# A change to a kernel

A Trainium2 kernel in raw Bass. Each change is traced through the code before it is run; then its result is given, and at the end why.

## The inputs

From the reference program:

~~~python
D_MODEL = 1024
BATCH = 1
SEQ = 512
DEPTH = 1
SSM_EXPAND = 2
D_INNER = SSM_EXPAND * D_MODEL
SSM_HEAD_DIM = 64
SSM_HEADS = D_INNER // SSM_HEAD_DIM
SSM_GROUPS = 8
SSM_HPG = SSM_HEADS // SSM_GROUPS
SSM_STATE = 128
SSM_CONV = 4
SSM_CHUNK = 128
SSM_XBC = D_INNER + 2 * SSM_GROUPS * SSM_STATE
ATT_HEAD_DIM = 64
ATT_HEADS = D_MODEL // ATT_HEAD_DIM
ATT_KV_GROUPS = 4
ATT_HPG = ATT_HEADS // ATT_KV_GROUPS
D_ATT = ATT_HEADS * ATT_HEAD_DIM
CMP_LEN = 32
CMP_STRIDE = 16
CMP_HIDDEN = 256
SEL_BLOCK = 64
SEL_TOPK = 16
WINDOW = 512
Q_BLOCK = 128
ROPE_THETA = 500000.0
ROPE_DIM = ATT_HEAD_DIM // 4
MLP_HIDDEN = 4 * D_MODEL
NORM_EPS = 1e-6
NEG = -1e30
BIG = 1e30
SPLIT_SIZES = (D_INNER, SSM_XBC, SSM_HEADS, D_ATT, 6 * ATT_KV_GROUPS * ATT_HEAD_DIM, 3 * ATT_HEADS, 2 * D_MODEL)
SPLIT_POINTS = tuple(int(v) for v in np.cumsum(SPLIT_SIZES)[:-1])
IN_COLS = sum(SPLIT_SIZES)
kernel_name = 'hybrid_ssd_nsa_gated_block'
~~~

The reference program's inputs, by name, type and shape:

~~~text
x: float32 [1, 512, 1024]
positions: int32 [1, 512]
g_norm_mix: float32 [1, 1024]
w_in: float32 [1, 1024, 10832]
conv_w: float32 [1, 4, 4096]
conv_b: float32 [1, 4096]
dt_bias: float32 [1, 32]
a_log: float32 [1, 32]
d_skip: float32 [1, 32]
g_ssm_norm: float32 [1, 2048]
w_ssm_branch: float32 [1, 2048, 1024]
cmp_pe_k: float32 [1, 32, 64]
cmp_pe_v: float32 [1, 32, 64]
w_cmp_k1: float32 [1, 2048, 256]
w_cmp_k2: float32 [1, 256, 64]
w_cmp_v1: float32 [1, 2048, 256]
w_cmp_v2: float32 [1, 256, 64]
w_attn_branch: float32 [1, 1024, 1024]
w_o: float32 [1, 1024, 1024]
g_norm_mlp: float32 [1, 1024]
w_up: float32 [1, 1024, 4096]
w_down: float32 [1, 4096, 1024]
g_norm_final: float32 [1024]
~~~

## The kernel

This version passes the check below. Parts that the changes do not touch are left out, as marked.

~~~python
from contextlib import ExitStack
import numpy as np
import concourse.bass as bass
from concourse import mybir
F32 = mybir.dt.float32
F32R = mybir.dt.float32r
BF16 = mybir.dt.bfloat16
I32 = mybir.dt.int32
ALU = mybir.AluOpType
ACT = mybir.ActivationFunctionType
AX = mybir.AxisListType
P = 128
S = 512
D = 1024
KT = D // P
NC = S // P
D_INNER = 2048
HEADS = 32
GROUPS = 8
# ... lines 20 to 23 left out
HD = 64
A_HEADS = 16
KVG = 4
# ... lines 27 to 39 left out
C_AG = C_KV + 6 * KVG * HD
C_MIX = C_AG + 3 * A_HEADS
# ... lines 42 to 44 left out
U_SSM = U_Q + 8
U_MIX = U_SSM + 6 * GROUPS
# ... lines 47 to 90 left out
        self.before, self.per = self.n, per
# ... lines 92 to 95 left out
def build(nc, a, out):
    ctx = ExitStack()
    with ctx:
# ... lines 99 to 102 left out
        def sb(name, shape, dt=F32, offset=None):
            size = 4 if dt in (F32, F32R, I32) else 2
            nbytes = (int(np.prod(shape[1:])) * size + 31) // 32 * 32
            where = at[0] if offset is None else offset
            if offset is None:
                at[0] += nbytes
            assert where + nbytes <= 229344, (name, where + nbytes)
            return nc.alloc_sbuf_tensor_at(name, list(shape), dt, offset=where)
# ... lines 111 to 117 left out
        mean_ssm = sb("mean_ssm", [P, P])
# ... lines 119 to 121 left out
        eps_col = sb("eps_col", [P, 8])
# ... lines 123 to 129 left out
        raw = [sb(f"raw{i}", [P, KT * P]) for i in range(2)]
        whi = [sb(f"whi{i}", [P, KT * P], F32R) for i in range(2)]
        wlo = [sb(f"wlo{i}", [P, KT * P], F32R) for i in range(2)]
        h_hi = sb("h_hi", [P, KT, S], F32R)
        h_lo = sb("h_lo", [P, KT, S], F32R)
        o_hi = sb("o_hi", [P, KT, S], F32R)
        o_lo = sb("o_lo", [P, KT, S], F32R)
        region = at[0]
        x_sb = sb("x_sb", [P, NC, D])
        xn = sb("xn", [P, NC, D])
        sq_junk = sb("sq_junk", [P, D])
# ... lines 141 to 147 left out
        kcx = sb("kcx", [P, 2, KVG, S])
        kT = sb("kT", [P, 2, 2, S])
        vtok = sb("vtok", [P, 2, NC, KVG * HD])
        assert at[0] <= region + 2 * 4 * NC * D
        at[0] = region + 2 * 4 * NC * D + 4 * D + 8 * 4 * S + 3 * 4 * S
        w1c = sb("w1c", [P, 2, 16, CMP_HID], offset=at[0] - 0)
        at[0] += 32768
        w2c = sb("w2c", [P, 2, 2, 2, HD])
# ... lines 156 to 160 left out
        cs = sb("cs", [P, 2, NC, 4, 32], offset=rt_at)
        vtmp = sb("vtmp", [P, 2, S])
        cmp_end = at[0]
        at[0] = region + 2 * 4 * NC * D
# ... lines 165 to 171 stand in the diff
        assert at[0] <= region + 2 * 4 * NC * D + 4 * D + 8 * 4 * S
        at[0] = region + 2 * 4 * NC * D + 4 * D + 8 * 4 * S + 3 * 4 * S
        q_s = sb("q_s", [P, 4, S])
        q_r = sb("q_r", [P, 4, S])
# ... lines 176 to 183 left out
        assert at[0] <= region + 2 * 4 * NC * D + 4 * D + 8 * 4 * S + 3 * 4 * S + 32768
        at[0] = region
        y_hi = sb("y_hi", [P, 2 * KT, S], F32R)
        y_lo = sb("y_lo", [P, 2 * KT, S], F32R)
        after_y = at[0]
        grp = sb("grp", [P, 6, S])
        xdt = sb("xdt", [P, NC, HPG * HD])
        xdd_at = at[0]
        xdd = sb("xdd", [P, NC - 1, HPG * HD])
# ... lines 193 to 197 left out
        prev = sb("prev", [P, NC - 1, HPG * HD])
        dtab = sb("dtab", [P, NC - 1, HPG * HD])
# ... lines 200 to 202 left out
        sq = xdt[:].rearrange("p (j c) n -> p j (c n)", j=2)
        rs = btok[:].rearrange("p c n -> p (c n)")
        at[0] = after_y
        m_hi = sb("m_hi", [P, KT, S], F32R)
        m_lo = sb("m_lo", [P, KT, S], F32R)
        sig = sb("sig", [P, 2, S])
        mt = sb("mt", [P, 2, S])
# ... lines 210 to 221 left out
        V_CW, V_CB, V_GMIX, V_GSSM, V_GMLP, V_PE, V_D = 0, 128, 160, 168, 184, 192, 224
        bank = [ctx.enter_context(nc.psum_tensor(f"bank{i}", [P, 512], F32)) for i in range(8)]
# ... lines 224 to 226 left out
        unit_done = sem("unit_done")
# ... lines 228 to 271 left out
        hid_zeroed = sem("hid_zeroed")
        hidr_ready = sem("hidr_ready")
        kvc_summed = sem("kvc_summed")
        kvc_ready = sem("kvc_ready")
# ... lines 276 to 278 left out
        cs_ready = sem("cs_ready")
        cs_read = sem("cs_read")
# ... lines 281 to 316 left out
        eo_ready = sem("eo_ready")
# ... lines 318 to 321 left out
        yln_ready = sem("yln_ready")
# ... lines 323 to 325 left out
        ylo_ready = sem("ylo_ready")
        ssm_steps = sem("ssm_steps")
        mix_sig = sem("mix_sig")
        mix_sum = sem("mix_sum")
        mix_part = sem("mix_part")
        mhi_ready = sem("mhi_ready")
        mlo_ready = sem("mlo_ready")
# ... lines 333 to 350 left out
        w_in = a["w_in"][0]
        def columns(weight, row0, col, width=P):
# ... lines 353 to 357 left out
        def _(sp):
# ... lines 359 to 376 left out
            sp.dma_start(pos_i[:], a["positions"].to_broadcast([P, S])).then_inc(small_loaded, 16)
# ... lines 378 to 382 left out
            load(0, 0, columns(w_in, 0, C_DT))
            load(1, 1, columns(w_in, 0, C_AG))
            for j in range(12):
                load(U_KV + j, j % 2, columns(w_in, 0, C_KV + P * j))
                if j == 1:
                    for i, name in enumerate(("w_cmp_k1", "w_cmp_v1")):
                        sp.dma_start(w1c[:, i], a[name][0].rearrange("(j p) n -> p j n", p=P)).then_inc(cmpw_loaded, 16)
                    for i, name in enumerate(("w_cmp_k2", "w_cmp_v2")):
                        for e in range(2):
                            sp.dma_start(w2c[:, i, :, e, :],
                                         a[name][0].rearrange("(j p) n -> p j n", p=P)).then_inc(cmpw_loaded, 16)
            with sp.Fori(0, 2) as rr:
                for j in range(4):
# ... lines 396 to 398 left out
                    dst = raw[j % 2][:].rearrange("p (k e n) -> p k e n", k=KT, e=2)
                    for e in range(2):
                        head = rr * 2 + ((2 * pp + e) * R + r2)
                        sp.dma_start(dst[:, :, e, :], columns(w_in, 0, head * HD + C_Q, HD)).then_inc(raw_loaded[j % 2], 16)
            with sp.Fori(1, GROUPS + 1) as after:
                for j, (width, col) in enumerate(((256, C_XS), (256, C_XS + P), (P, C_B), (P, C_C),
                                                  (256, C_Z), (256, C_Z + P))):
                    load(after * 6 + (U_SSM - 6 + j), j % 2, columns(w_in, 0, after * width + (col - width)))
# ... lines 407 to 415 stand in the diff
                return weight[bass.ds(row, 2 * P), half * 512:(half + 1) * 512].rearrange("(k p) n -> p k n", p=P)
            for j in range(8):
                load(U_WO + j, j % 2, rows(a["w_o"][0], (j % 4) * 2 * P, j // 4))
                if j == 2:
                    sp.wait_ge(unit_done, U_WO)
                    sp.dma_start(x1[:], a["x"][0].rearrange("(c p) n -> p c n", p=P)).then_inc(x1_loaded, 16)
            with sp.Fori(0, 4) as q:
                for j in range(8):
                    load(q * 16 + (U_MLP + j), j % 2, columns(a["w_up"][0], 0, q * D + j * P))
                for j in range(8):
                    load(q * 16 + (U_MLP + 8 + j), j % 2, rows(a["w_down"][0], q * D + (j % 4) * 2 * P, j // 4))
            sp.wait_ge(unit_done, U_MLP)
            sp.dma_start(gfin[:], a["g_norm_final"].rearrange("(a n) -> a n", a=1).to_broadcast([P, D])).then_inc(gfin_loaded, 16)
# ... lines 429 to 436 left out
        MIX_LANDED = SSM_LANDED + 16 * 3 * GROUPS
# ... lines 438 to 441 left out
        def _(pool):
            nc.gpsimd.memset(ones[:], 1.0).then_inc(ones_set, 1)
            nc.gpsimd.memset(mean_ssm[:], GROUPS / D_INNER).then_inc(ones_set, 1)
            nc.gpsimd.memset(eps_col[:], EPS).then_inc(ones_set, 1)
            with pool.Fori(0, UNITS // 2) as pair:
# ... lines 447 to 451 left out
        def _(act):
            def split(u, slot, landed):
                act.wait_ge(raw_loaded[slot], landed)
                if not (isinstance(u, int) and u < 2):
                    act.wait_ge(unit_done, u - 1)
# ... lines 457 to 478 left out
            act.wait_ge(unit_done, 1)
# ... lines 480 to 485 left out
            nc.scalar.activation(dtw[:, 4, :], dtw[:, 3, :], ACT.Ln).then_inc(dt_log, 1)
            split(3, 1, loaded(3))
            nc.scalar.activation(ag[:], bank[1][0:48, :], ACT.Sigmoid).then_inc(unit_read[1], 1)
            for j in range(12):
# ... lines 490 to 495 left out
                if kind in (3, 5):
                    b = kind // 4
                    act.wait_ge(unit_done, u + 1)
# ... lines 499 to 509 left out
                if j in (6, 10):
                    i = j // 10
                    act.wait_ge(hid_summed, i + 1)
                    act.wait_ge(hid_zeroed, 1)
# ... lines 514 to 516 left out
            with act.Fori(0, 2) as rr:
                for j in range(4):
                    act.wait_ge(unit_done, rr * 4 + (U_Q + j + 1))
                    act.wait_ge(raw_loaded[j % 2], rr * 64 + (KV_LANDED + 64) if j < 2 else rr * 48 + (KV_LANDED + 96))
                    nc.scalar.activation(whi[j % 2][:], raw[j % 2][:], ACT.Copy).then_inc(whi_ready, 1)
                    nc.scalar.activation(q_s[:, j, :], bank[j % 2][:], ACT.Copy,
                                         scale=float(HD) ** -0.5).then_inc(q_copied, 1)
# ... lines 524 to 526 left out
                def exp(n):
# ... lines 528 to 531 left out
                    nc.scalar.activation(prob[n % 3][:, 0:w], score_bank(n)[:, 0:w], ACT.Exp,
                                         bias=nmax[:, n % 4:n % 4 + 1],
                                         accum_out=esum[:, n % 4:n % 4 + 1]).then_inc(exp_ready, 1)
                def high_out(g4):
                    i, g = divmod(g4, KVG)
                    act.wait_ge(pv_done, rr * 64 + (4 * g4 + 4))
                    nc.scalar.activation(o_hi[:, bass.ds(rr + 2 * g, 1), i * P:(i + 1) * P],
# ... lines 539 to 560 left out
                    if n % 4 == 1 and n > 4:
                        high_out(n // 4 - 1)
                high_out(15)
            def split_next(landed, done, slot):
# ... lines 565 to 573 stand in the diff
                    act.wait_ge(yn_ready, g * 2 + (j + 1))
                    nc.scalar.activation(y_hi[:, bass.ds(g * 2 + j, 1), :], yt[:, j:j + 1, :], ACT.Copy).then_inc(yhi_ready, 1)
            def group(g, first):
                def arrive(j):
# ... lines 578 to 580 left out
                def conv_first(j):
                    nc.scalar.activation(grp[:, j, :], bank[j % 2][:], ACT.Identity,
                                         scale=vt[:, bass.ds(tile_of(j) + (V_CW + 3 * 32), 1)],
                                         bias=vt[:, bass.ds(tile_of(j) + V_CB, 1)]).then_inc(conv_begun, 1)
# ... lines 585 to 593 left out
                if not first:
                    norm_tail(g - 1)
# ... lines 596 to 608 left out
                for j in range(2):
                    act.wait_ge(eo_summed, g * 2 + (j + 1))
                    nc.scalar.activation(eo[:, j, :], bank[6 + j][:, P:S], ACT.Exp).then_inc(eo_ready, 1)
                for j in range(2):
                    act.wait_ge(y_gated, g * 2 + (j + 1))
                    nc.scalar.activation(sq[:, j, :], yt[:, j, :], ACT.Square).then_inc(ysq_ready, 1)
# ... lines 615 to 631 stand in the diff
                act.wait_ge(ready, count)
                for c in range(NC):
                    if c:
                        act.wait_ge(n2_sumsq[i], c)
# ... lines 636 to 640 left out
            for k in range(KT):
                act.wait_ge(xn2_turned, k + 1)
                nc.scalar.activation(h_hi[:, k, :], bank[k % 4][:], ACT.Copy,
# ... lines 644 to 656 left out
            with act.Fori(0, 3) as q:
# ... lines 658 to 661 left out
        def _(dve):
# ... lines 663 to 667 left out
            def norm_rstd(src, dst, gate_sem):
                dve.wait_ge(gate_sem, NC)
                V.tensor_scalar(stat[:, 4:8], stat[:, 0:4], 1.0 / D, EPS, ALU.mult, ALU.add).then_inc(ms_ready, 1)
# ... lines 671 to 674 left out
            for c in range(NC):
                V.tensor_scalar(xn[:, c, :], x_sb[:, c, :], stat[:, 12 + c:13 + c], None,
                                ALU.mult).then_inc(xn_ready, 1)
# ... lines 678 to 680 left out
            for k in range(KT):
                dve.wait_ge(hhi_ready, k + 1)
                V.scalar_tensor_tensor(h_lo[:, k, :], bank[3 + k % 4][:], vt[:, V_GMIX + k:V_GMIX + k + 1],
                                       h_hi[:, k, :].bitcast(F32), ALU.mult, ALU.subtract).then_inc(hlo_ready, 1)
# ... lines 685 to 694 left out
            for n, part in enumerate((PI_A, PI_B, PI_C)):
                step.wait()
                step(V.scalar_tensor_tensor(rt[:, n % 2, :], rt[:, 2, :], -part, rt[:, 1 - n % 2, :],
                                            ALU.mult, ALU.add))
            step.wait()
            step(V.tensor_scalar(rt[:, 1, :], rt[:, 0, :], np.pi / 2, None, ALU.add))
# ... lines 701 to 703 left out
            step(V.scalar_tensor_tensor(rt[:, 1, :], rt[:, 2, :], -TWO_PI, rt[:, 1, :], ALU.mult, ALU.add))
# ... lines 705 to 707 left out
            V.tensor_scalar(ropeS[:], ropeS[:], cst[:, K_F + 1:K_F + 2], None, ALU.mult).then_inc(rope_ready, 1)
            dve.wait_ge(unit_done, 1)
            V.tensor_scalar(dtw[:, 0, :], bank[0][0:HEADS, :], small[:, 0:1], None, ALU.add).then_inc(unit_read[0], 1)
            dve.wait_ge(unit_read[0], 1)
            V.scalar_tensor_tensor(dtw[:, 1, :], dtw[:, 0, :], -1.0, dtw[:, 0, :],
                                   ALU.mult, ALU.min).then_inc(dt_neg, 1)
            dve.wait_ge(dt_exp, 2)
            V.tensor_scalar(dtw[:, 3, :], dtw[:, 2, :], 1.0, None, ALU.add).then_inc(dt_one, 1)
# ... lines 716 to 720 left out
            step(V.tensor_tensor(dtw[:, 5, :], dtw[:, 5, :], dtw[:, 6, :], ALU.add))
            dve.wait_ge(dt_log, 1)
            step(V.tensor_tensor(dtw[:, 7, :], dtw[:, 4, :], dtw[:, 6, :], ALU.add))
# ... lines 724 to 726 left out
            step(V.tensor_tensor(dtw[:, 7, :], dtw[:, 7, :], dtw[:, 3, :], ALU.mult))
            step.wait()
            step(V.tensor_tensor(dtw[:, 7, :], dtw[:, 7, :], dtw[:, 2, :], ALU.mult))
            step.wait()
            V.scalar_tensor_tensor(dtw[:, 1, :], dtw[:, 0, :], 0.0, dtw[:, 7, :], ALU.max, ALU.add).then_inc(dt_ready, 1)
            dve.wait_ge(dt_ready, 1)
            V.tensor_scalar(dtw[:, 4, :], dtw[:, 1, :], small[:, 2:3], -1.0, ALU.mult, ALU.mult).then_inc(dt_ready, 1)
# ... lines 734 to 740 stand in the diff
                    V.tensor_scalar(blk[:, jj, 0:KVG * CMP].rearrange("p (g k) -> p g k", g=KVG),
                                    kcx[:, i, :, 2 * jj:2 * jj + 16 * (CMP - 1) + 1:16],
                                    vt[:, V_PE + 16 * i + jj:V_PE + 16 * i + jj + 1], None,
                                    ALU.add).then_inc(blk_ready, 1)
            for j in range(12):
                u = U_KV + j
                kind, pp = divmod(j, 2)
                if kind < 2:
                    dve.wait_ge(unit_done, u + 1)
                    for e in range(2):
                        src = bank[u % 2][e * HD:(e + 1) * HD, :]
                        step(V.tensor_copy(kcx[0:HD, kind, 2 * pp + e, :], src))
                        ins = V.tensor_copy(kcx[HD:P, kind, 2 * pp + e, 0:S - 1], src[:, 1:S])
# ... lines 754 to 757 left out
                elif kind in (2, 4):
                    b = kind // 4
                    dve.wait_ge(unit_done, u + 1)
# ... lines 761 to 767 left out
                    step(V.tensor_tensor(rtmp[:], bank[6 + pp][:], ropeS[:], ALU.mult))
                    step(V.tensor_tensor(kT[:, b, pp, :], kT[:, b, pp, :], ropeC[:], ALU.mult))
                    step.wait()
                    V.tensor_tensor(kT[:, b, pp, :], kT[:, b, pp, :], rtmp[:], ALU.add).then_inc(k_ready, 1)
# ... lines 772 to 777 left out
                if j == 4:
                    dve.wait_ge(dec_ready, 1)
                    step(V.tensor_tensor(dd[:], dtT[:, 0], decs[:, 0], ALU.mult))
                    V.tensor_copy(stri_r[:], stri).then_inc(dta_split, 1)
                    V.tensor_copy(dta_parts[:, 0], dtT[:, 1]).then_inc(dta_split, 1)
                    dve.wait_ge(dta_split, 2)
                    V.tensor_tensor(dta_parts[:, 1], dtT[:, 1], dta_parts[:, 0].bitcast(F32),
# ... lines 785 to 795 stand in the diff
                    V.tensor_copy(hidr[:].rearrange("p h g e k -> p (h g) e k"),
                                  hv.unsqueeze(2).to_broadcast([P, 8, 4, 32])).then_inc(hidr_ready, 1)
                    step(V.tensor_scalar(cbias[:], cmask, -1.0, -NEG, ALU.add, ALU.mult))
            dve.wait_ge(kvc_summed, 2)
            V.tensor_copy(vc[:].rearrange("p g d -> p (g d)"), bank[3][:, 0:256]).then_inc(kvc_ready, 1)
            step.wait()
            with dve.Fori(0, 2) as rr:
                step.loop(rr, 4 * 2 + 4 * 5 + 64)
                for j in range(4):
                    dve.wait_ge(q_swapped, rr * 4 + (j + 1))
                    if j:
                        dve.wait_ge(q_ready, rr * 4 + j)
                    step(V.tensor_tensor(rtmp[:], bank[6 + j % 2][:], ropeS[:], ALU.mult))
                    step(V.tensor_tensor(q_r[:, j, :], q_s[:, j, :], ropeC[:], ALU.mult))
# ... lines 810 to 825 stand in the diff
                    step.wait()
                    V.tensor_tensor(cp[:, 0].rearrange("p (e h) k -> p e h k", e=2), cs[:, :, i],
                                    cst8[:, 3, :].rearrange("p (e h) -> p e h", e=2).unsqueeze(3).to_broadcast([P, 2, 4, 32]),
                                    ALU.subtract).then_inc(cs_centred, 1)
                def cmp_probs(i):
                    dve.wait_ge(cs_exp, rr * NC + (i + 1))
                    step(V.tensor_reduce(cst8[:, 0, :], cp[:, 1], AX.X, ALU.add))
                    step(V.tensor_tensor(cp[:, 0], cp[:, 1], cmask[:, i, :].unsqueeze(1).to_broadcast([P, 8, 32]),
                                         ALU.mult))
# ... lines 835 to 838 left out
                    step(V.tensor_tensor(cst8[:, 2, :].rearrange("p (e m r) -> p e m r", e=2, m=2),
                                         cst8[:, 1, :].rearrange("p (e m r) -> p e m r", e=2, m=2), gates, ALU.mult))
                    step.wait()
                    V.tensor_tensor(cp[:, 2], cp[:, 0], cst8[:, 2, :].unsqueeze(2).to_broadcast([P, 8, 32]),
                                    ALU.mult).then_inc(cp_ready, 1)
# ... lines 844 to 848 left out
                def scale_probs(n):
# ... lines 850 to 855 left out
                    V.tensor_scalar(prob[n % 3][:, 0:w], prob[n % 3][:, 0:w], rsum[:, n % 4:n % 4 + 1],
                                    gate[:, i, bass.ds(rr * 2 + (16 * (br + 1) + g * R + r2), 1)],
                                    ALU.mult, ALU.mult).then_inc(prob_ready, 1)
                def low_out(g4):
                    i, g = divmod(g4, KVG)
                    dve.wait_ge(ohi_ready, rr * 16 + (g4 + 1))
                    where = (slice(None), bass.ds(rr + 2 * g, 1), slice(i * P, (i + 1) * P))
                    V.tensor_tensor(o_lo[where], bank[6 + g % 2][:, 0:P].unsqueeze(1), o_hi[where].bitcast(F32),
# ... lines 864 to 882 left out
            def norm_tail(g):
                dve.wait_ge(y_gated, g * 2 + 2)
                dve.wait_ge(yrs_ready, g + 1)
                for j in range(2):
                    V.scalar_tensor_tensor(yt[:, j, :], yt[:, j, :], vt[:, bass.ds(g * 2 + (V_GSSM + j), 1)], rs,
                                           ALU.mult, ALU.mult).then_inc(yn_ready, 1)
                for j in range(2):
                    where = bass.ds(g * 2 + j, 1)
                    dve.wait_ge(yhi_ready, g * 2 + (j + 1))
                    dve.wait_ge(yn_ready, g * 2 + (j + 1))
                    V.tensor_tensor(y_lo[:, where, :], yt[:, j:j + 1, :], y_hi[:, where, :].bitcast(F32),
                                    ALU.subtract).then_inc(ylo_ready, 1)
            steps = Steps(dve, ssm_steps)
            dve.wait_ge(dta_split, 3)
            def group(g, first):
                steps.n, steps.base = 0, g * 8
                heads = bass.ds(g * HPG, HPG)
                V.tensor_copy(dtab[:].rearrange("p c (h d) -> p c h d", h=HPG),
                              dtT[:, 1, 1:NC, heads].unsqueeze(3).to_broadcast([P, NC - 1, HPG, HD])).then_inc(dtab_ready, 1)
                def seg_operand(c):
                    if c or not first:
                        dve.wait_ge(seg_summed, g * 4 + c)
                    for part, to in enumerate((seg_hi, seg_lo)):
                        V.tensor_tensor(to[:], tri.unsqueeze(1).to_broadcast([P, HPG, P]),
                                        dta_parts[:, part, c, heads].bitcast(F32).unsqueeze(2).to_broadcast([P, HPG, P]),
                                        ALU.mult).then_inc(segr_ready, 1)
# ... lines 909 to 928 left out
                for n in range(2):
                    dve.wait_ge(x_turned, g * 2 + (n + 1))
                    src = bank[2 + n][:].rearrange("p (c h d) -> p c h d", c=2, h=HPG)
                    V.tensor_tensor(xdt[:, 2 * n:2 * n + 2].rearrange("p c (h d) -> p c h d", h=HPG), src,
                                    dtT[:, 0, 2 * n:2 * n + 2, heads].unsqueeze(3).to_broadcast([P, 2, HPG, HD]),
                                    ALU.mult).then_inc(xdt_ready, 1)
                    w = 2 - n
                    V.tensor_tensor(xdd[:, 2 * n:2 * n + w].rearrange("p c (h d) -> p c h d", h=HPG), src[:, 0:w],
                                    dd[:, 2 * n:2 * n + w, heads].unsqueeze(3).to_broadcast([P, w, HPG, HD]),
                                    ALU.mult).then_inc(xdd_ready, 1)
                dve.wait_ge(cb_done, g + 1)
                V.tensor_tensor(cbm[:], bank[5][:].rearrange("p (c l) -> p c l", c=NC),
                                tri.unsqueeze(1).to_broadcast([P, NC, P]), ALU.mult).then_inc(cbm_ready, 1)
                dve.wait_ge(cbm_ready, g + 1)
                for c in range(NC):
                    dve.wait_ge(dec_exp, g * 4 + (c + 1))
                    V.tensor_tensor(mdec[:, c], mdec[:, c], cbm[:, c, :].unsqueeze(1).to_broadcast([P, HPG, P]),
                                    ALU.mult).then_inc(mdec_ready, 1)
                dve.wait_ge(st_done, g + 1)
                V.tensor_copy(prev[:, 0, :], bank[4][:, 0:256]).then_inc(prev_ready, 1)
                for c in range(1, NC - 1):
                    dve.wait_ge(prev_ready, g * 3 + c)
                    steps(V.tensor_tensor(prev[:, c, :].rearrange("p (h d) -> p h d", h=HPG),
                                          prev[:, c - 1, :].rearrange("p (h d) -> p h d", h=HPG),
                                          decs[:, 1, c, heads].unsqueeze(2).to_broadcast([P, HPG, HD]), ALU.mult))
                    steps.wait()
                    V.tensor_tensor(prev[:, c, :], prev[:, c, :], bank[4 + c // 2][:, (c % 2) * 256:(c % 2) * 256 + 256],
                                    ALU.add).then_inc(prev_ready, 1)
                for j in range(2):
                    dve.wait_ge(yd_done, g * 2 + (j + 1))
                    steps(V.scalar_tensor_tensor(yt[:, j, :], grp[:, j, :], vt[:, bass.ds(g * 2 + (V_D + j), 1)],
                                                 bank[2 + j][:], ALU.mult, ALU.add))
                for j in range(2):
                    dve.wait_ge(eo_ready, g * 2 + (j + 1))
                    dve.wait_ge(yo_done, g * 2 + (j + 1))
                    steps(V.tensor_tensor(eo[:, j, :], bank[4 + j][:, P:S], eo[:, j, :], ALU.mult))
                    steps.wait()
                    steps(V.tensor_tensor(yt[:, j, P:S], yt[:, j, P:S], eo[:, j, :], ALU.add))
                    dve.wait_ge(unit_read[j], g + Z_READ)
                    steps.wait()
                    V.tensor_tensor(yt[:, j, :], yt[:, j, :], grp[:, 4 + j, :], ALU.mult).then_inc(y_gated, 1)
                assert steps.n == 8
# ... lines 971 to 985 stand in the diff
                    dve.wait_ge(mhi_ready, m * 2 + (t + 1))
                    V.tensor_tensor(m_lo[:, where, :], mt[:, 0:1, :], m_hi[:, where, :].bitcast(F32),
                                    ALU.subtract).then_inc(mlo_ready, 1)
            dve.wait_ge(x1_loaded, 16)
            for half in range(2):
                dve.wait_ge(unit_done, U_WO + 4 * half + 4)
                for c in range(NC):
                    cols = slice(half * 512, half * 512 + 512)
                    V.tensor_tensor(x1[:, c, cols], bank[4 * half + c][:], x1[:, c, cols], ALU.add).then_inc(x1_ready, 1)
            def norm_rstd2(i):
                dve.wait_ge(n2_sumsq[i], NC)
                V.tensor_scalar(stat2[:, i, 4:8], stat2[:, i, 0:4], 1.0 / D, EPS, ALU.mult, ALU.add).then_inc(n2_ms[i], 1)
# ... lines 998 to 1001 left out
            for c in range(NC):
                V.tensor_scalar(xn2[:, c, :], x1[:, c, :], stat2[:, 0, 12 + c:13 + c], None, ALU.mult).then_inc(xn2_ready, 1)
            for k in range(KT):
                dve.wait_ge(h2hi_ready, k + 1)
                V.scalar_tensor_tensor(h_lo[:, k, :], bank[k % 4][:], vt[:, V_GMLP + k:V_GMLP + k + 1],
                                       h_hi[:, k, :].bitcast(F32), ALU.mult, ALU.subtract).then_inc(h2lo_ready, 1)
            dve.sem_inc(down_added, 4)
            with dve.Fori(0, 4) as q:
                for j in range(9):
                    if j < 8:
# ... lines 1012 to 1014 left out
                        V.tensor_tensor(uf[:, j % 2, :], rel[:, j % 2, :], rel[:, j % 2, :], ALU.mult).then_inc(uf_ready, 1)
# ... lines 1016 to 1019 left out
                for half in range(2):
                    cols = slice(half * 512, half * 512 + 512)
                    for c in (2, 3, 0, 1):
                        dve.wait_ge(unit_done, q * 16 + (U_MLP + 8 + 4 * half + 4))
                        V.tensor_tensor(x1[:, c, cols], bank[4 * (1 - half) + c][:], x1[:, c, cols],
                                        ALU.add).then_inc(down_added, 1)
            norm_rstd2(1)
            dve.wait_ge(gfin_loaded, 16)
            for c in range(NC):
                V.scalar_tensor_tensor(xn2[:, c, :], x1[:, c, :], stat2[:, 1, 12 + c:13 + c], gfin[:],
                                       ALU.mult, ALU.mult).then_inc(out_ready, 1)
        @block.tensor
        def _(pe):
            T = nc.tensor
            def unit(u, slot, read=None):
# ... lines 1035 to 1045 left out
                mm.then_inc(unit_done, 1)
# ... lines 1047 to 1061 left out
            pe.wait_ge(hlo_ready, KT)
            unit(0, 0)
            unit(1, 1)
            def swap(src, bank_to, signal):
                T.matmul(bank_to[:], perm, src, start=True, stop=True).then_inc(signal, 1)
# ... lines 1067 to 1080 left out
            def hidden(i):
# ... lines 1082 to 1084 left out
                for half in range(2):
                    for jj in range(16):
                        if half == 0:
                            pe.wait_ge(blk_ready, 16 * i + jj + 1)
                        mm = T.matmul(bank[2 + i][:, half * P:(half + 1) * P].rearrange("p (g k) -> p g k", k=32)[:, :, 0:CMP],
                                      w1c[:, i, jj, half * P:(half + 1) * P],
                                      blk[:, jj, 0:KVG * CMP].rearrange("p (g k) -> p g k", k=CMP),
                                      start=(jj == 0), stop=(jj == 15))
                mm.then_inc(hid_summed, 1)
            for j in range(12):
                u = U_KV + j
                unit(u, u % 2, u // 2)
                if j == 1:
                    pe.wait_ge(dt_ready, 2)
                    pe.wait_ge(vec_ready, 1)
                    for i, row in enumerate((1, 4)):
                        for c in range(NC):
                            n = (i * NC + c) * HEADS
                            mm = T.transpose(bank[2][:, n:n + HEADS], dtw[:, row, c * P:(c + 1) * P],
                                             ident[0:HEADS, 0:HEADS])
                    mm.then_inc(dt_turned, 1)
                if j == 2:
                    pe.wait_ge(unit_read[1], 1)
                    for c in range(NC):
                        mm = T.transpose(bank[4][:, c * 48:(c + 1) * 48], ag[:, c * P:(c + 1) * P],
# ... lines 1110 to 1114 left out
                    T.matmul(bank[3][:, 0:P], stri, dta, start=True, stop=True)
                    T.matmul(bank[3][:, P:2 * P], ones[:], dta, start=True, stop=True).then_inc(dec_summed, 1)
# ... lines 1117 to 1122 left out
                if j == 7:
                    pe.wait_ge(hid_ready, 1)
                    for half in range(2):
                        mm = T.matmul(bank[2][:, 0:P], w2c[:, 0, half].rearrange("p e d -> p (e d)"),
                                      hid[:, 0, half].rearrange("p g k -> p (g k)"), start=(half == 0), stop=(half == 1))
                    mm.then_inc(kvc_summed, 1)
                if j == 11:
# ... lines 1130 to 1137 stand in the diff
            pe.wait_ge(v_ready, 4)
            with pe.Fori(0, 2) as rr:
                for j in range(4):
                    u = rr * 4 + (U_Q + j)
# ... lines 1142 to 1147 left out
                    if j:
                        if j == 3:
                            pe.wait_ge(q_ready, rr * 4 + 1)
                        pe.wait_ge(q_copied, rr * 4 + j)
                        swap(q_s[:, j - 1, :], bank[6 + (j - 1) % 2], q_swapped)
                pe.wait_ge(q_ready, rr * 4 + 2)
# ... lines 1154 to 1168 stand in the diff
                        pe.wait_ge(pcT_ready, rr * NC + i)
                    for t in range(2):
                        mm = T.transpose(bank[0][:, t * P:(t + 1) * P],
                                         cp[:, 2, 4 * t:4 * t + 4, :].rearrange("p h k -> p (h k)"), ident)
                    mm.then_inc(cp_turned, 1)
                def scores(n):
# ... lines 1175 to 1177 left out
                    rows = slice(e * HD, (e + 1) * HD)
# ... lines 1179 to 1181 left out
                    T.matmul(to[:, 0:(i + 1) * P], q_r[rows, 2 * pp + r2, i * P:(i + 1) * P],
                             kT[rows, br, pp, 0:(i + 1) * P], start=True, stop=True)
                    T.matmul(to[:, i * P:(i + 1) * P], ident_bf[:], causal_bf[:],
                             start=False, stop=True, skip_group_check=True).then_inc(s_ready, 1)
                def turn(n):
# ... lines 1187 to 1189 left out
                    for t in range(n // 16 + 1):
                        mm = T.transpose(bank[4 + n % 2][:, t * P:(t + 1) * P], prob[n % 3][:, t * P:(t + 1) * P], ident)
                    mm.then_inc(prob_turned, 1)
                def weigh(n):
                    i, b = divmod(n, 16)
                    g, r2, br = b // 4, b // 2 % 2, b % 2
                    to = bank[6 + g % 2][r2 * HD:(r2 + 1) * HD, 0:P]
                    if b % 4 == 0 and n >= 8:
                        pe.wait_ge(olo_ready, rr * 16 + (n // 4 - 1))
                    if br == 1:
                        pe.wait_ge(pcT_ready, rr * NC + (i + 1))
                        t, m = g % 2, g // 2 * 2 + r2
                        rows = slice(32 * m, 32 * m + 32)
                        T.matmul(to, vc[rows, g, :], pcT[i % 2][rows, t, :], start=False, stop=False)
                    pe.wait_ge(pT_ready, rr * 64 + (n + 1))
                    for t in range(i + 1):
                        mm = T.matmul(to, vtok[:, br, t, g * HD:(g + 1) * HD], pT[n % 2][:, t * P:(t + 1) * P],
                                      start=(br == 0 and t == 0), stop=(br == 1 and t == i))
                    mm.then_inc(pv_done, 1)
                cmp_scores()
                pe.wait_ge(q_ready, rr * 4 + 4)
# ... lines 1211 to 1217 stand in the diff
                    turn(n)
                    if n:
                        weigh(n - 1)
                    if n == 1:
                        cmp_turn(0)
                    if n % 16 == 11 and n < 48:
# ... lines 1224 to 1233 stand in the diff
                    if j < 2:
                        pe.wait_ge(unit_read[j], g + Z_READ - 1)
                    else:
                        pe.wait_ge(conv_summed, g * 4 + (j - 1))
                    unit(g * 6 + (U_SSM + j), j % 2)
                def seg(c):
# ... lines 1240 to 1242 left out
                    elif not first:
                        pe.wait_ge(eo_ready, g * 2 - 1 + c)
                    for part in (seg_hi, seg_lo):
                        mm = T.matmul(bank[6 + c % 2][:], stri_r[:], part[:].rearrange("p h l -> p (h l)"),
# ... lines 1247 to 1250 left out
                if not first:
                    norm_sum(g - 1)
# ... lines 1253 to 1256 left out
                if not first:
                    pe.wait_ge(yrs_ready, g)
                pe.wait_ge(conv_ready, g * 4 + 2)
                for n in range(2):
                    for c in range(2 * n, 2 * n + 2):
                        for j in range(2):
                            mm = T.transpose(bank[2 + n][:, (c % 2) * 256 + j * P:(c % 2) * 256 + (j + 1) * P],
# ... lines 1264 to 1266 left out
                for c in range(NC):
                    mm = T.transpose(bank[4][:, c * P:(c + 1) * P], grp[:, 2, c * P:(c + 1) * P], ident)
                mm.then_inc(b_turned, 1)
                pe.wait_ge(conv_ready, g * 4 + 4)
                for c in range(NC):
                    tok = slice(c * P, (c + 1) * P)
                    mm = T.matmul(bank[5][:, tok], grp[:, 2, tok], grp[:, 3, tok], start=True, stop=True)
# ... lines 1274 to 1278 left out
                for c in range(NC - 1):
                    mm = T.matmul(bank[4 + c // 2][:, (c % 2) * 256:(c % 2) * 256 + 256], btok[:, c, :], xdd[:, c, :],
# ... lines 1281 to 1283 left out
                for j in range(2):
                    for c in range(NC):
                        for e in range(2):
                            h = 2 * j + e
                            mm = T.matmul(bank[2 + j][e * HD:(e + 1) * HD, c * P:(c + 1) * P],
                                          xdt[:, c, h * HD:(h + 1) * HD], mdec[:, c, h, :], start=True, stop=True)
                    mm.then_inc(yd_done, 1)
                for j in range(2):
                    for c in range(1, NC):
                        mm = T.matmul(bank[6 + j][:, c * P:(c + 1) * P], dtab[:, c - 1, j * P:(j + 1) * P], tri,
# ... lines 1294 to 1296 left out
                for j in range(2):
                    for c in range(1, NC):
                        mm = T.matmul(bank[4 + j][:, c * P:(c + 1) * P], prev[:, c - 1, j * P:(j + 1) * P],
                                      grp[:, 3, c * P:(c + 1) * P], start=True, stop=True)
                    mm.then_inc(yo_done, 1)
# ... lines 1302 to 1308 stand in the diff
                    for n, part in enumerate((hi, lo)):
                        T.matmul(to[:], whi[slot][:, k * P:(k + 1) * P], part[:, k0 + k, :],
                                 start=(start and k == 0 and n == 0), stop=False)
                pe.wait_ge(wlo_ready, u + 1)
                for k in range(KT):
                    mm = T.matmul(to[:], wlo[slot][:, k * P:(k + 1) * P], hi[:, k0 + k, :],
                                  start=False, stop=(stop and k == KT - 1))
                mm.then_inc(unit_done, 1)
            def product_rows(u, slot, banks, hi, lo, k0, start, stop):
                pe.wait_ge(whi_ready, u + 1)
                for c in range(NC):
                    tok = slice(c * P, (c + 1) * P)
                    for k in range(2):
                        for n, part in enumerate((hi, lo)):
                            T.matmul(banks[c][:], part[:, k0 + k, tok], whi[slot][:, k * 512:(k + 1) * 512],
                                     start=(start and k == 0 and n == 0), stop=False)
                pe.wait_ge(wlo_ready, u + 1)
                for c in range(NC):
                    tok = slice(c * P, (c + 1) * P)
                    for k in range(2):
# ... lines 1329 to 1349 stand in the diff
                if k == 0:
                    pe.wait_ge(xn2_ready, NC)
                if k >= 4:
                    pe.wait_ge(h2lo_ready, k - 3)
                for c in range(NC):
                    mm = T.transpose(bank[k % 4][:, c * P:(c + 1) * P], xn2[:, c, k * P:(k + 1) * P], ident)
                mm.then_inc(xn2_turned, 1)
            pe.wait_ge(h2lo_ready, KT)
            with pe.Fori(0, 4) as q:
                for j in range(8):
# ... lines 1360 to 1363 left out
                    product(q * 16 + (U_MLP + j), j % 2, bank[2 + j % 2], h_hi, h_lo, 0, True, True)
                for j in range(8):
                    half, kb = divmod(j, 4)
                    if kb == 0 and half == 1:
                        pe.wait_ge(relu_ready, q * 8 + 8)
                        pe.wait_ge(down_added, q * 8 + 4)
                    pe.wait_ge(ulo_ready, q * 8 + (2 * kb + 2))
                    mm = product_rows(q * 16 + (U_MLP + 8 + j), j % 2, bank[4 * (1 - half):4 * (1 - half) + 4],
                                      u_hi, u_lo, 2 * kb, kb == 0, kb == 3)
                    mm.then_inc(unit_done, 1)
def kernel(**inputs):
# ... lines 1375 to 1385 left out
    out = nc.dram_tensor("out", (1, S, D), F32, kind="ExternalOutput").ap()
# ... lines 1387 to 1389 left out
~~~

## The check

Each version is built for the chip and then run in the instruction-level simulator with its race detector on. The run must end, and the outputs must be finite and agree with the reference within bounds. A version can fail by a data race, a semaphore race, a deadlock, NaN or inf, wrong values, a read of memory that it has not written, or a refusal by the build. The simulator fills memory that was never written with NaN and refuses most reads of bytes that still belong to an earlier tile.

## Change 1, to the kernel above

~~~diff
--- before.py
+++ after.py
@@ -165,7 +165,7 @@
         blk = sb("blk", [P, 16, P])
         hid = sb("hid", [P, 2, 2, KVG, 32])
         hidr = sb("hidr", [P, 2, KVG, 4, 32])
-        kc = sb("kc", [P, 2, P])
+        kc = sb("kc", [P, KVG, 32])
         vc = sb("vc", [P, KVG, HD])
         cbias = sb("cbias", [P, NC, 32])
         rtmp = sb("rtmp", [P, S])
@@ -407,9 +407,9 @@
             with sp.Fori(0, 4) as m:
                 for t in range(2):
                     col = m * 256 + t * P
-                    for i, (weight, row0, c0) in enumerate(((a["w_ssm_branch"][0], 0, 0), (a["w_ssm_branch"][0], D, 0),
-                                                            (w_in, 0, C_MIX), (a["w_attn_branch"][0], 0, 0),
-                                                            (w_in, 0, C_MIX + D))):
+                    for i, (weight, row0, c0) in enumerate(((w_in, 0, C_MIX), (w_in, 0, C_MIX + D),
+                                                            (a["w_attn_branch"][0], 0, 0),
+                                                            (a["w_ssm_branch"][0], 0, 0), (a["w_ssm_branch"][0], D, 0))):
                         j = 5 * t + i
                         load(m * 10 + (U_MIX + j), j % 2, columns(weight, row0, col + c0))
             def rows(weight, row, half):
@@ -565,9 +565,9 @@
                 act.wait_ge(unit_done, done)
                 act.wait_ge(raw_loaded[slot], landed)
                 nc.scalar.activation(whi[slot][:], raw[slot][:], ACT.Copy).then_inc(whi_ready, 1)
-            def norm_tail(g):
+            def norm_tail(g, sums=2):
                 act.wait_ge(yms_done, g + 1)
-                nc.scalar.activation(rs, bank[2][:], ACT.Ln, bias=eps_col[:, 0:1]).then_inc(yln_ready, 1)
+                nc.scalar.activation(rs, bank[sums][:], ACT.Ln, bias=eps_col[:, 0:1]).then_inc(yln_ready, 1)
                 act.wait_ge(yln_ready, g + 1)
                 nc.scalar.activation(rs, rs, ACT.Exp, scale=-0.5).then_inc(yrs_ready, 1)
                 for j in range(2):
@@ -615,17 +615,20 @@
             group(0, first=True)
             with act.Fori(1, GROUPS) as g:
                 group(g, first=False)
-            norm_tail(GROUPS - 1)
-            with act.Fori(0, 4) as m:
+            def mix(m, first):
                 for t in range(2):
                     for i in range(5):
                         j = 5 * t + i
                         split_next(m * 80 + (MIX_LANDED + 16 * (j // 2 + 1)), m * 10 + (U_MIX + j + 1), j % 2)
-                        if i in (2, 4):
-                            nc.scalar.activation(sig[:, i // 2 - 1, :], bank[4 * t + (1 if i == 2 else 3)][:],
-                                                 ACT.Sigmoid).then_inc(mix_sig, 1)
+                        if i < 2:
+                            nc.scalar.activation(sig[:, i, :], bank[4 * t + i][:], ACT.Sigmoid).then_inc(mix_sig, 1)
+                        if first and j == 1:
+                            norm_tail(GROUPS - 1, sums=6)
                     act.wait_ge(mix_sum, m * 2 + (t + 1))
                     nc.scalar.activation(m_hi[:, bass.ds(m * 2 + t, 1), :], mt[:, 0:1, :], ACT.Copy).then_inc(mhi_ready, 1)
+            mix(0, first=True)
+            with act.Fori(1, 4) as m:
+                mix(m, first=False)
             for j in range(8):
                 split_next(WO_LANDED + 16 * (j // 2 + 1), U_WO + j + 1, j % 2)
             def norm_squares2(i, ready, count):
@@ -734,7 +737,6 @@
             def blocks(i):
                 if i == 0:
                     V.memset(hid[:], 0.0).then_inc(hid_zeroed, 1)
-                    V.memset(kc[:], 0.0).then_inc(hid_zeroed, 1)
                 else:
                     dve.wait_ge(hid_summed, 1)
                 for jj in range(16):
@@ -785,11 +787,7 @@
                                     ALU.subtract).then_inc(dta_split, 1)
                 if j == 8:
                     dve.wait_ge(kvc_summed, 1)
-                    dve.wait_ge(hid_zeroed, 2)
-                    for e in range(2):
-                        V.tensor_copy(kc[e * HD:(e + 1) * HD, :, 32 * e:32 * e + 32],
-                                      bank[2][e * HD:(e + 1) * HD, 0:P].rearrange("p (m e k) -> p m e k", m=2, e=2)[:, :, e],
-                                      ).then_inc(kvc_ready, 1)
+                    V.tensor_copy(kc[:].rearrange("p g k -> p (g k)"), bank[2][:, 0:P]).then_inc(kvc_ready, 1)
                 if j == 10:
                     dve.wait_ge(hid_ready, 2)
                     hv = hid[:, 1].rearrange("p h g k -> p (h g) k")
@@ -810,16 +808,13 @@
                     step.wait()
                     V.tensor_tensor(q_r[:, j, :], q_r[:, j, :], rtmp[:], ALU.add).then_inc(q_ready, 1)
                 def cmp_read():
-                    for half in range(2):
-                        tiles = slice(2 * half, 2 * half + 2)
-                        dve.wait_ge(cs_ready, rr * 2 + (half + 1))
-                        for e in range(2):
-                            V.tensor_tensor(cs[:, e, tiles],
-                                            bank[half][:].rearrange("p (i h e k) -> p i h e k", i=2, e=2, k=32)[:, :, :, e],
-                                            cbias[:, tiles].unsqueeze(2).to_broadcast([P, 2, 4, 32]),
-                                            ALU.add).then_inc(cs_read, 1)
+                    for e in range(2):
+                        dve.wait_ge(cs_ready, rr * 2 + (e + 1))
+                        V.tensor_tensor(cs[:, e], bank[e][:].rearrange("p (i h k) -> p i h k", i=NC, k=32),
+                                        cbias[:].unsqueeze(2).to_broadcast([P, NC, 4, 32]),
+                                        ALU.add).then_inc(cs_read, 1)
                 def cmp_centre(i):
-                    dve.wait_ge(cs_read, rr * 4 + 4)
+                    dve.wait_ge(cs_read, rr * 2 + 2)
                     if i:
                         dve.wait_ge(cp_turned, rr * NC + i)
                     step(V.tensor_reduce(cst8[:, 3, :].rearrange("p (e h) -> p e h", e=2), cs[:, :, i], AX.X, ALU.max))
@@ -971,15 +966,15 @@
             group(0, first=True)
             with dve.Fori(1, GROUPS) as g:
                 group(g, first=False)
+            dve.sem_inc(mlo_ready, 2)
             norm_tail(GROUPS - 1)
-            dve.sem_inc(mlo_ready, 2)
             with dve.Fori(0, 4) as m:
                 for t in range(2):
-                    for i in range(2):
-                        dve.wait_ge(mix_sig, m * 4 + (2 * t + i + 1))
-                        if i == 0:
-                            dve.wait_ge(mlo_ready, m * 2 + (t + 2))
-                        V.tensor_tensor(mt[:, i, :], bank[4 * t + 2 * i][:], sig[:, i, :], ALU.mult).then_inc(mix_part, 1)
+                    dve.wait_ge(mix_sig, m * 4 + (2 * t + 2))
+                    dve.wait_ge(mlo_ready, m * 2 + (t + 2))
+                    for i, done in ((1, 3), (0, 5)):
+                        dve.wait_ge(unit_done, m * 10 + (U_MIX + 5 * t + done))
+                        V.tensor_tensor(mt[:, i, :], bank[4 * t + 3 - i][:], sig[:, i, :], ALU.mult).then_inc(mix_part, 1)
                     dve.wait_ge(mix_part, m * 4 + (2 * t + 2))
                     V.tensor_tensor(mt[:, 0, :], mt[:, 0, :], mt[:, 1, :], ALU.add).then_inc(mix_sum, 1)
                     where = bass.ds(m * 2 + t, 1)
@@ -1130,8 +1125,8 @@
                     pe.wait_ge(hidr_ready, 1)
                     for g in range(KVG):
                         for half in range(2):
-                            mm = T.matmul(bank[3][:, g * HD:(g + 2) * HD], hidr[:, half, g].rearrange("p e k -> p (e k)"),
-                                          w2c[:, 1, half].rearrange("p e d -> p (e d)"),
+                            mm = T.matmul(bank[3][:, g * HD:(g + 1) * HD], hidr[:, half, g].rearrange("p e k -> p (e k)"),
+                                          w2c[:, 1, half, 0, :],
                                           start=(half == 0), stop=(half == 1))
                     mm.then_inc(kvc_summed, 1)
             turn_v(1, 1)
@@ -1154,15 +1149,15 @@
                 pe.wait_ge(q_copied, rr * 4 + 4)
                 swap(q_s[:, 3, :], bank[7], q_swapped)
                 def cmp_scores():
-                    pe.wait_ge(kvc_ready, 3)
-                    for i in range(NC):
-                        for m in range(4):
-                            n = (i % 2 * 4 + m) * 64
-                            w = min(P, S - n)
-                            mm = T.matmul(bank[i // 2][:, n:n + w], q_s[:, m, i * P:(i + 1) * P],
-                                          kc[:, m // 2, 0:w], start=True, stop=True)
-                        if i % 2:
-                            mm.then_inc(cs_ready, 1)
+                    pe.wait_ge(kvc_ready, 2)
+                    for e in range(2):
+                        rows = slice(e * HD, (e + 1) * HD)
+                        for i in range(NC):
+                            for m in range(4):
+                                n = (i * 4 + m) * 32
+                                mm = T.matmul(bank[e][:, n:n + 32], q_s[rows, m, i * P:(i + 1) * P],
+                                              kc[rows, m // 2 * 2 + e, :], start=True, stop=True)
+                        mm.then_inc(cs_ready, 1)
                 def cmp_turn(i):
                     pe.wait_ge(cp_ready, rr * NC + (i + 1))
                     if i:
@@ -1211,7 +1206,7 @@
                 pe.wait_ge(k_ready, 4)
                 scores(0)
                 scores(1)
-                pe.wait_ge(cs_read, rr * 4 + 4)
+                pe.wait_ge(cs_read, rr * 2 + 2)
                 for n in range(64):
                     if n + 2 < 64:
                         scores(n + 2)
@@ -1224,10 +1219,10 @@
                         cmp_turn(n // 16 + 1)
                 weigh(63)
                 pe.wait_ge(olo_ready, rr * 16 + 16)
-            def norm_sum(g):
+            def norm_sum(g, sums=2):
                 for j in range(2):
                     pe.wait_ge(ysq_ready, g * 2 + (j + 1))
-                    mm = T.matmul(bank[2][:], mean_ssm[:], sq[:, j, :], start=(j == 0), stop=(j == 1))
+                    mm = T.matmul(bank[sums][:], mean_ssm[:], sq[:, j, :], start=(j == 0), stop=(j == 1))
                 mm.then_inc(yms_done, 1)
             def group(g, first):
                 def group_unit(j):
@@ -1302,7 +1297,6 @@
             group(0, first=True)
             with pe.Fori(1, GROUPS) as g:
                 group(g, first=False)
-            norm_sum(GROUPS - 1)
             def product(u, slot, to, hi, lo, k0, start, stop):
                 pe.wait_ge(whi_ready, u + 1)
                 for k in range(KT):
@@ -1329,21 +1323,30 @@
                         mm = T.matmul(banks[c][:], hi[:, k0 + k, tok], wlo[slot][:, k * 512:(k + 1) * 512],
                                       start=False, stop=(stop and k == 1))
                 return mm
-            pe.wait_ge(ylo_ready, 2 * GROUPS)
+            def mix(m, first):
+                for t in range(2):
+                    pe.wait_ge(mlo_ready, m * 2 + (t + 1))
+                    for i, (hi, lo, k0, start, stop) in enumerate((
+                            (h_hi, h_lo, 0, True, True), (h_hi, h_lo, 0, True, True), (o_hi, o_lo, 0, True, True),
+                            (y_hi, y_lo, 0, True, False), (y_hi, y_lo, KT, False, True))):
+                        j = 5 * t + i
+                        if first and j == 3:
+                            pe.wait_ge(ylo_ready, 2 * GROUPS)
+                        product(m * 10 + (U_MIX + j), j % 2, bank[4 * t + min(i, 3)], hi, lo, k0, start, stop)
+                        if first and j == 0:
+                            pe.wait_ge(eo_ready, 2 * GROUPS)
+                            norm_sum(GROUPS - 1, sums=6)
             pe.wait_ge(unit_read[0], U_Q // 2 + GROUPS)
             pe.wait_ge(unit_read[1], U_Q // 2 + GROUPS)
-            with pe.Fori(0, 4) as m:
-                for t in range(2):
-                    pe.wait_ge(mlo_ready, m * 2 + (t + 1))
-                    for i, (b, hi, lo, k0, start, stop) in enumerate((
-                            (0, y_hi, y_lo, 0, True, False), (0, y_hi, y_lo, KT, False, True),
-                            (1, h_hi, h_lo, 0, True, True), (2, o_hi, o_lo, 0, True, True),
-                            (3, h_hi, h_lo, 0, True, True))):
-                        j = 5 * t + i
-                        product(m * 10 + (U_MIX + j), j % 2, bank[4 * t + b], hi, lo, k0, start, stop)
-            pe.wait_ge(mlo_ready, KT + 2)
+            mix(0, first=True)
+            with pe.Fori(1, 4) as m:
+                mix(m, first=False)
             for j in range(8):
                 half, kb = divmod(j, 4)
+                if kb == 3 and half == 0:
+                    pe.wait_ge(mlo_ready, KT + 2)
+                elif kb == 0 and half == 0:
+                    pe.wait_ge(mlo_ready, KT + 1)
                 mm = product_rows(U_WO + j, j % 2, bank[4 * half:4 * half + 4], m_hi, m_lo, 2 * kb, kb == 0, kb == 3)
                 mm.then_inc(unit_done, 1)
             for k in range(KT):
~~~

### Trace

1. The diff, hunk by hunk.
- `kc` goes from `[P, 2, P]` (1024 B) to `[P, KVG, 32]` (512 B). `vc`, `cbias` and `rtmp` move down 512 B.
- The sync queue loads the mix weights as gate, gate, attention, ssm, ssm.
- ACT `norm_tail` gets `sums`. Its mix loop becomes `mix(m, first)` with the last `norm_tail` inside.
- DVE drops the `kc` memset and its `hid_zeroed` increment. One copy now fills `kc`. `cmp_read` goes by `e`, and `cs_read` counts 2 per trip.
- DVE moves `sem_inc(mlo_ready, 2)` ahead of the last `norm_tail`. The mix products wait on `unit_done`.
- PE narrows the V compression matmul to 64 columns. `cmp_scores` uses 64-row operands. `norm_sum` gets `sums`. Mix is reordered, and the `mlo_ready` waits before `w_o` are split.

2. Does the shifted layout hit live bytes? From the base B = region+32768: blk ends at 8192, hid 10240, hidr 14336, kc 14848, vc 15872, cbias 16384 and rtmp 18432. The assert allows 20480. The printed spacing suggests that `dtw` lies over part of this; its declaration is left out. The late `dtw` rows belong to DVE chains that end in `dt_ready`, and DVE waits on it before any KV work. Row 4, transposed by PE, precedes `dt_turned`. The moved tiles are first written by DVE much later. Closed on the printed order.

3. Does `kc` hold written, correct data in all 128 columns? The K matmul writes `bank[2][:, 0:P]` with columns `(g k)`, and its rows `(e d)` hold the weights twice because `w2c` is loaded for both e. `hid` is zeroed in full, so k=31 is defined. The copy takes `[P,128]` to `[P,128]`. Old block m, half e came from g=2m+e, and the new index `m // 2 * 2 + e` for m=0..3 gives e, e, 2+e, 2+e, the same groups. `hid_zeroed` now ends at 1, and ACT waits for 1. `kvc_ready` gets 1+1=2, and PE waits for 2.

4. Are the 64-row score matmuls sound? For e=0, n runs 0, 32, ..., 480 in bank 0; e=1 does the same in bank 1. Each is a closed start/stop group in disjoint columns. A later start clears only bits, as the Trainium skill's PSUM page says, so the data stay. The same page warns that different row tiles must not write one bank at once; here rows 0-63 write bank 0 and rows 64-127 write bank 1. The banks are free after `q_copied` ≥ rr*4+4. `cs_ready` is 2 per trip: 1, 2, then 3, 4. DVE may read bank 0 while PE writes bank 1. The layout `(i h k)` is 4·4·32=512 and `cbias` broadcasts over h. `cs_read` ends at 2 and 4, matching both printed waits. `score_bank` is left out, but the guard before `scores(2)` remains.

5. V compression: g=3 writes columns 192:256, K=128, N=64, `w2c[:, 1, half, 0, :]`. All 256 columns that `vc` reads are written, with the values that the overlapping 128-wide form left.

6. Do the mix operands pair up? Unit i=0 is C_MIX in bank 4t, i=1 is C_MIX+D in 4t+1, i=2 attention in 4t+2, and i=3,4 ssm accumulated in 4t+3. ACT writes `sig[:, i]` from bank 4t+i after `unit_done` ≥ U_MIX+j+1, which is unit j complete. DVE i=1 takes bank 4t+2 with sig 1 after 3 units. DVE i=0 takes bank 4t+3 with sig 0 after 5. The gates pair as before, and the sync list matches PE's order.

7. Is there a cycle around the moved `norm_tail`? PE runs product 0, waits `eo_ready` 16, and runs `norm_sum(7)` into bank 6 on `ysq_ready` 16, all supplied by group 7. It then runs products 1 and 2. ACT j=0 waits for product 0 and supplies whi for unit 2. ACT j=1 waits for product 1, supplies whi for unit 3, and enters `norm_tail`. DVE meets `yrs_ready` 8 and yields `yn_ready` 16, ACT yields `yhi_ready`, and DVE `ylo_ready` 16. PE needs that only at product 3. Product 4 needs ACT j=2, which waits for product 2. No cycle.

8. Are the PSUM banks free in trip m=0? Banks 0 and 1 are guarded by both `unit_read` waits, kept before mix. Bank 6: both eo exponentials have read it by `eo_ready` 16. Bank 2: product 2 follows `norm_sum`, whose `ysq_ready` follows `y_gated` 16 and so the DVE reads of yd. Bank 3 is later still. Banks 4 and 5 were last read before `y_gated`. The bank 6 read by Ln precedes `ylo_ready` 16, before product 7. Closed.

9. Does the early `sig` write destroy data that `norm_tail` needs? `sig` starts at after_y+32768 and spans 4096 B; ACT now writes it before `rs` and `yt` are used. `sq` lies at after_y+12288..16384, clear of it, and `norm_sum` read it anyway before product 1. The addresses of `btok` (which is `rs`) and `yt` stand in left-out lines, so overlap cannot be decided. For other tiles there, PE reads ended before product 0 completed, and DVE group reads before `y_gated`. `mt` and `m_hi` are still written after DVE's `norm_tail`.

10. Recurring mix trips. `mlo_ready` starts at 2. PE asks 1, 2, 3 (tile 0 done), and at m=3,t=1 asks 8 (tile 5 done), so each bank half has been read. DVE asks 2, 3, ..., 9, so the previous tile's `m_lo` is finished before either `mt` half is rewritten. ACT's `mix_sum` wait precedes each new sigmoid, guarding `sig`. `mix_sig` and `mix_part` are 2 per tile, consistent with m*4+2t+2.

11. `w_o`: kb=0 waits 9, meaning seven tiles, with tile 6 (banks 0-3) consumed; kb 0..2 read tiles 0-5. kb=3 waits 10, giving tiles 6 and 7. Half 1 uses banks 4-7 after that. Total increments are 2+8=10, so the wait is met.

12. Weighing: counts, banks and operand pairings all close. The riskiest new access is `norm_sum` into bank 6 amid the mix, closed by `pe.wait_ge(eo_ready, 2 * GROUPS)`. What remains open is the placement of `yt` and `btok` against `sig`. The forecast is that the version passes.

Verdict before the run: it passes the check (chance of passing: 77 in 100).

### Result

The version passed the check.

## Why change 1 passed

A near version deadlocked:

~~~text
DeadlockException: Deadlock detected!
simulate(): machine quiescent with 8 timeline(s) still parked — deadlock:
  Core 0: DVE waits for ACT, ACT waits for PE, PE waits for DVE.
  The program has branches, so an instruction said to be still to come may never run.
  Core 0: DVE is stuck at I-4071 (TensorScalarPtr, kernel.py:882): yrs_ready (Sem204) is 7 and must be >= 8. ACT I-1672 (Activation, kernel.py:572) would add 1, but comes 10 instructions after I-1662, where ACT is stuck.
[cut]
~~~

From that version to this one:

~~~diff
--- before.py
+++ after.py
@@ -967,6 +967,6 @@
             with dve.Fori(1, GROUPS) as g:
                 group(g, first=False)
+            dve.sem_inc(mlo_ready, 2)
             norm_tail(GROUPS - 1)
-            dve.sem_inc(mlo_ready, 2)
             with dve.Fori(0, 4) as m:
                 for t in range(2):
~~~

The riskiest place is the first mix tile. PE now runs `norm_sum(GROUPS - 1, sums=6)` inside `mix(0, first=True)`, after product 0, and `pe.wait_ge(mlo_ready, m * 2 + (t + 1))` stands before that product. It needs `mlo_ready` ≥ 1, and only DVE raises it. The line that keeps it right is `dve.sem_inc(mlo_ready, 2)` ahead of `norm_tail(GROUPS - 1)`.

The near version had the increment after `norm_tail`. DVE then stopped at `dve.wait_ge(yrs_ready, g + 1)`: the message gives `yrs_ready` as 7, needed 8. ACT would add the missing 1 in its own `norm_tail`, 10 instructions past where it is stuck. The part of the message shown does not print ACT's and PE's waits. They are likely ACT's wait for product 0 in `split_next` (`unit_done` ≥ U_MIX + 1) and PE's wait for `mlo_ready` ≥ 1.

In the earlier passing kernel the late increment was harmless: PE ran `norm_sum(GROUPS - 1)`, and ACT `norm_tail(GROUPS - 1)`, before any mix wait. The seed only stands for two tiles with nothing to protect yet, so raising it early drops no needed order: PE still waits for `eo_ready` 16 before bank 6 and `ylo_ready` 16 before product 3.

The deciding rule comes from the code: a wait must not depend on an increment that another engine has queued behind a wait for work that comes after the first wait.

On a chip. No chip run of this version is shown, and a pass in the simulator leaves that open.

The trace in hindsight. The forecast was right. Step 7 decided it by following PE, ACT and DVE round the moved `norm_tail`, but its chain starts at "PE runs product 0" and omits the `mlo_ready` ≥ 1 wait in front of it. Step 10 says "`mlo_ready` starts at 2" without noting that the seed now precedes DVE's `norm_tail`, the one fact separating this version from the deadlocked one. Step 1 does list the move, but no later step uses it. One detail of step 8 is false: it says that both eo exponentials read bank 6, but the code reads `bank[6 + j]`, so only the first reads bank 6 and the second reads bank 7. Its conclusion holds, since `eo_ready` 16 covers both.

Step 2 guessed at the place of `dtw` and step 9 left `btok` and `yt` against `sig` open, both on left-out lines. The pass settles these doubts for the simulator's run only. The `mlo_ready` counts recount: PE asks 1 to 8 in the mix, then 9 and 10, and 2 + 8 = 10 increments arrive.

To carry over. When work that another engine waits for is moved behind a wait on a pre-seeded semaphore, check that the seeding increment comes before the seeding engine's own wait for that work. Start the cycle check at the first wait of the moved block, not at its first product.
